# A change to a kernel

A Trainium2 kernel in raw Bass. Each change is traced through the code before it is run; then its result is given, and at the end why.

## The inputs

From the reference program:

~~~python
D_MODEL = 1024
BATCH = 1
SEQ = 256
DEPTH = 2
GRID_W = 64
N_MIXERS = 4
GROUP_WIDTH = D_MODEL // N_MIXERS
HEAD_DIM = 64
Q_BLOCK = 128
EPS = 1e-6
NA_HEADS = GROUP_WIDTH // HEAD_DIM
NA_WIN_ROWS = 8
NA_WIN_COLS = 16
DIFF_HEADS = GROUP_WIDTH // HEAD_DIM
DIFF_QK_DIM = HEAD_DIM // 2
DIFF_V_DIM = HEAD_DIM
GQA_HEADS = GROUP_WIDTH // HEAD_DIM
GQA_KV_HEADS = GQA_HEADS // 2
ROPE_THETA = 10000.0
MLA_HEADS = GROUP_WIDTH // HEAD_DIM
MLA_Q_LORA = GROUP_WIDTH
MLA_KV_LORA = GROUP_WIDTH // 2
MLA_NOPE_DIM = HEAD_DIM
MLA_ROPE_DIM = HEAD_DIM // 2
MLA_V_DIM = HEAD_DIM
D_FF = -(-8 * D_MODEL // (3 * 256)) * 256
IN_SIZES = (
    NA_HEADS * HEAD_DIM, NA_HEADS * HEAD_DIM, NA_HEADS * HEAD_DIM,
    DIFF_HEADS * 2 * DIFF_QK_DIM, DIFF_HEADS * 2 * DIFF_QK_DIM, DIFF_HEADS * DIFF_V_DIM,
    GQA_HEADS * HEAD_DIM, GQA_KV_HEADS * HEAD_DIM, GQA_KV_HEADS * HEAD_DIM,
    MLA_Q_LORA, MLA_KV_LORA, MLA_ROPE_DIM,
)
IN_WIDTH = sum(IN_SIZES)
DEPTH_2 = 4
def setup_inputs(seed=0):
    out = dict(first_inputs(seed))
    for name, value in second_inputs(seed + 1).items():
        if name != "x":
            out[name + "_2"] = value
    return out
def setup_inputs(seed=0):
    import zlib
    import numpy as np
    out = dict(_drawn_inputs(seed))
    spreads = {}
    factors = {'diff_lambda_q2': 3.659,
     'gqa_q_norm': 7.432,
     'gqa_k_norm': 7.125,
     'mla_q_norm': 6.372,
     'mla_kv_norm': 3.713,
     'ada_b_2': 2.767,
     'norm_gain_2': 3.075,
     'swa_sinks_2': 8.0,
     'gla_b_gate_2': 8.0,
     'gla_head_norm_2': 8.0}
    for name, (base, spread) in spreads.items():
        noise = np.random.default_rng([zlib.crc32(name.encode()), seed]).standard_normal(out[name].shape)
        drawn = base * np.exp(spread * noise) if base else spread * noise
        out[name] = __import__('jax').numpy.asarray(drawn.astype(out[name].dtype))
    for name, factor in factors.items():
        out[name] = (out[name] * factor).astype(out[name].dtype)
    return out
~~~

## The kernel

This version passes the check below. Parts that the changes do not touch are left out, as marked.

~~~python
import math
from contextlib import ExitStack
import numpy as np
import concourse.bass as bass
from concourse import mybir
P = 128
D = 1024
SEQ = 256
NT = SEQ // P
KT = D // P
HD = 64
DFF = 2816
# ... lines 13 to 36 left out
class Plan:
# ... lines 38 to 56 left out
        return self.unit_end.get(h, (None, None))
    def score(self, h):
        return self.begin.get(h)
    def transpose(self, h):
        return self.begin.get(h - 2)
# ... lines 62 to 68 stand in the diff
SWA = Plan([4] * 6, [2] * 8 + [1] * 15 + [2, 2, 1, 2, 2], range(6, 22), [11, 13, 15, 17, 20, 21, 23, 25],
           "00 01 10 02 03 11 12 13", [2, 4, 6, 8, 13, 17, 20, 24], 16)
GLA = Plan([4] * 13, [3, 4, 1] + [1] * 60, [], [45, 46, 49, 50, 52, 53, 55, 57], "00 10 01 11 02 12 03 13")
GLA_LEVEL = {16: 0, 18: 1, 22: 2, 26: 3, 30: 4, 34: 5, 38: 6}
GLA_STATE = {39: 1, 40: 2, 41: 3}
# ... lines 74 to 88 left out
def build(nc, wts, ada, ada_b, x_in, c_row, rel_bias, col1, row1, gain_mix, gain_ffn, col2, row2,
# ... lines 90 to 93 left out
    with ctx:
        def sb(name, shape, dt=f32):
            return ctx.enter_context(nc.sbuf_tensor(name, shape, dt))
        def sem(name):
            return ctx.enter_context(nc.semaphore(name))
# ... lines 99 to 103 left out
        cvec = sb("cvec", [P, D])
# ... lines 105 to 108 left out
        x = sb("x", [P, NT, D])
        rows = sb("rows", [P, NT, D])
        gain = sb("gain", [P, D])
# ... lines 112 to 148 left out
        psu = ctx.enter_context(nc.psum_tensor("psu", [P, 2, 512], f32))
        pso = ctx.enter_context(nc.psum_tensor("pso", [P, 512], f32))
        psm = ctx.enter_context(nc.psum_tensor("psm", [P, 512], f32))
        psy = ctx.enter_context(nc.psum_tensor("psy", [P, 4, 512], f32))
        ps8 = psy[:].rearrange("p b (c n) -> p (b c) n", c=2)
        psy2 = psy[:].rearrange("p (t b) n -> p t (b n)", t=NT)
        dfq, dfk, dfv, naq = (w(512 * i, 512) for i in range(4))
        mcq, gqr, gqT, mv = (w(512 * i, 512) for i in range(4, 8))
# ... lines 157 to 162 left out
        scratch = rows[:].rearrange("p t n -> p (t n)")
# ... lines 164 to 189 left out
        bank_free = sem("bank_free")
# ... lines 191 to 216 left out
        o_evac = sem("o_evac")
# ... lines 218 to 221 left out
        gq_tr = sem("gq_tr")
        gq_lam = sem("gq_lam")
        gqa_ready = sem("gqa_ready")
# ... lines 225 to 322 left out
        def _(sp):
# ... lines 324 to 353 left out
            for t in range(NT):
                sp.wait_ge(out_ready, t + 1)
                sp.dma_start(out[:, t], rows[:, t]).then_inc(stored, 16)
# ... lines 357 to 367 left out
        def _(pool):
# ... lines 369 to 372 left out
            for l in range(DEPTH1):
# ... lines 374 to 377 left out
                if l == 0:
                    pool.wait_ge(h_ready, 8)
                    pool.dma_start(cvec[:], c_row[0].partition_broadcast(P)).then_inc(c_loaded, 16)
                    pool.wait_ge(bank_free, 2)
# ... lines 382 to 397 left out
            pool.wait_ge(o_evac, item0[0] + 16)
# ... lines 399 to 403 left out
            for g4 in range(4):
                pool.dma_start(ada_raw[:, g4 // 2, g4 % 2 * D:(g4 % 2 + 1) * D],
                               fox_rows[g4 * D:(g4 + 1) * D].partition_broadcast(P)).then_inc(fox_row[g4], 16)
# ... lines 407 to 423 left out
            pool.dma_start(nab[:, 0:D], final_gain[0].partition_broadcast(P)).then_inc(gain_loaded, 16)
        mm = nc.tensor.matmul
        def pe_unit_cols(pe, c, bank, n=2):
# ... lines 427 to 491 left out
        def pe_in_quarter(pe, l, c, j, part, b0, kind, q):
# ... lines 493 to 495 left out
            if part == 0:
                pe.wait_ge(lo_done, unit_no(l, c) + 1)
                pe.wait_ge(bank_free, b0 + j - 1)
# ... lines 499 to 506 left out
        def pe_turn(pe, g, m, bank=1):
# ... lines 508 to 512 left out
        def pe_slab_quarter(pe, l, c, s, part, g, first_t=0):
# ... lines 514 to 524 left out
            for ff, half in chunks:
                cols = slice(ff * 1024 + half * 512, ff * 1024 + half * 512 + 512)
                for j, (h, b) in enumerate(((ahi, whi[:, k]), (alo, whi[:, k]), (ahi, wlo[:, k]))):
                    last = mm(psy[:, 2 * t + half, :], h[:, (2 * s + ff) % 4, toks], b[:, cols],
# ... lines 529 to 534 left out
        def act_turn(act, l, c, m, g, bank=1):
# ... lines 536 to 538 left out
            nc.scalar.copy(ahi[:, m % 4], psu[:, bank, 0:SEQ]).then_inc(m_hi, 1)
        def dve_turn(dve, m, g, bank=1):
            dve.wait_ge(m_hi, 8 * g + m + 1)
            nc.vector.tensor_tensor(alo[:, m % 4], psu[:, bank, 0:SEQ], ahi[:, m % 4].bitcast(f32), ALU.subtract).then_inc(m_lo, 1)
        def pe_norm(pe, m, q):
            def turned(kt, t):
                return mm(ps8[:, kt, t * P:(t + 1) * P], x[:, t, kt * P:(kt + 1) * P], rows[:, t, 0:P],
# ... lines 546 to 554 left out
        def pe_ffn(pe, l, c0, n, bo, par):
            def gu(c, i, f, bank):
                pe.wait_ge(lo_done, unit_no(l, c, i) + 1)
                pe.wait_ge(bank_free, bo + f - 1)
                pe_unit_cols(pe, c, bank).then_inc(unit_mm, 1)
            def dn(c, i, s, aslot, last_step=False):
# ... lines 561 to 565 left out
                for t, half, ff in chunks:
                    toks = slice(t * P, t * P + P)
                    cols = slice(ff * 1024 + half * 512, ff * 1024 + half * 512 + 512)
                    for j, (h, b) in enumerate(((ahi, whi[:, k]), (alo, whi[:, k]), (ahi, wlo[:, k]))):
                        last = mm(psy[:, 2 * t + half, :], h[:, aslot + ff, toks], b[:, cols],
# ... lines 571 to 575 left out
            pe.wait_ge(bank_free, bo)
            pe_lead_cols(pe, l, c0, (par, 1 - par), 2 * n + 1)
            for b in range(4):
                mm(fold(psy[:, b, :], 4, P), zeros[:], zeros[:].unsqueeze(1).to_broadcast([P, 4, P]),
# ... lines 580 to 587 left out
        def score_at(plan, k):
            return psy[:, 2] if plan.joint[k] and k % 2 == 1 else psu[:, 0]
# ... lines 590 to 594 left out
        def pe_begin(pe, I0, items, plan, h, first):
# ... lines 596 to 606 left out
            if k is not None and (k % 2 == 0 or not plan.joint[k]):
                heads = items[k:k + 2] if plan.joint[k] else items[k:k + 1]
                if k >= 1:
                    pe.wait_ge(max_ready if items[k - 1]["table"] is not None else p_ready, I0 + k)
                for it in heads:
                    if it["pre"] is not None:
                        pe.wait_ge(*it["pre"])
# ... lines 614 to 621 left out
        def pe_value(pe, I0, items, plan, h):
            k = plan.value(h)
            if k is not None:
                it = items[k]
                pe.wait_ge(pt_ready, I0 + k + 1)
                if k >= 1:
                    pe.wait_ge(o_evac, I0 + k)
                if it["vpre"] is not None:
                    pe.wait_ge(*it["vpre"])
                for t, kc, at in blocks(it):
                    last = mm(psm[:, t * HD:(t + 1) * HD], probT[:, k % 2, at:at + P],
                              it["v"][kc], start=(kc == 0), stop=(kc == 1 or at == P))
                last.then_inc(o_done, 1)
        def pe_mix_turn(pe, I0, plan, h, g):
            m = plan.turn.get(h)
            if m is not None:
                pe.wait_ge(o_evac, I0 + 2 * m + 2)
                pe_turn(pe, g, m)
# ... lines 640 to 649 stand in the diff
            if k is not None:
                act.wait_ge(t_done, I0 + k + 1)
                if k >= 2:
                    act.wait_ge(o_done, I0 + k - 1)
                lo = spans(items[k])[0].start
                nc.scalar.copy(probT[:, k % 2, lo:], pso[:, lo:]).then_inc(pt_ready, 1)
        def act_exp(act, I0, items, plan, h):
            k = plan.score(h)
            if k is not None:
                it = items[k]
                act.wait_ge(max_ready, I0 + k + 1)
                plain = it["table"] is None
# ... lines 662 to 666 left out
                for t, span in enumerate(spans(it)):
                    last = nc.scalar.activation(prob[:, k % 2, span], src[:, span], ACT.Exp, bias=nmax[:, k % 4, t:t + 1],
                                                scale=1.0 if plain else -1.0,
                                                accum_out=psum_[:, k % 4, t:t + 1])
                last.then_inc(p_ready, 1)
        def dve_divide(dve, I0, it, k):
# ... lines 673 to 678 left out
            if it["pair"] == 1:
                nc.vector.tensor_scalar(rsum[:, k % 4], rsum[:, k % 4], lamt[:, 4:5], None, ALU.mult)
                nc.vector.drain()
            o = rows[:, :, it["col"]:it["col"] + HD]
            dst = fold(h32[:, 0, 0:P], NT, HD) if it["pair"] == 1 else o
            last = nc.vector.tensor_tensor(dst, fold(psm[:, 0:P], NT, HD), rsum[:, k % 4].unsqueeze(2).to_broadcast([P, NT, HD]),
                                           ALU.mult)
            if it["pair"] == 1:
                nc.vector.drain()
                last = nc.vector.tensor_tensor(o, o, dst, ALU.subtract)
            last.then_inc(o_evac, 1)
        def dve_negated(dve, I0, it, k, src):
            dve.wait_ge(s_done, I0 + k + 1)
            if it["table"] is None:
# ... lines 693 to 697 left out
            for t, span in enumerate(spans(it)):
                last = nc.vector.tensor_tensor_reduce(prob[:, k % 2, span], src[:, span], it["table"](t), -it["slope"],
# ... lines 700 to 735 left out
        def act_mean(t, half, src, junk, sums, to):
            first = nc.scalar.activation(junk, src, ACT.Square, accum_out=sums)
            nc.scalar.drain()
            if half == 0:
                nc.scalar.activation(mean[:, t:t + 1], sums, ACT.Identity, bias=epsc[:], scale=1.0 / D)
                return first, None
            return first, nc.scalar.activation(to, sums, ACT.Sqrt, bias=mean[:, t:t + 1], scale=1.0 / D)
        CHUNKS = ((0,), (1,), (2, 3), (4, 5), (6, 7))
        def act_sums(act, m):
            for t in range(NT):
                if t == 0 and m <= 2 * DEPTH1:
# ... lines 747 to 750 left out
                    nc.scalar.activation(rows[:, t], x[:, t], ACT.Square, accum_out=ss[:, 2 * t:2 * t + 1])
                    nc.scalar.drain()
                    nc.scalar.activation(sd[:, t:t + 1], ss[:, 2 * t:2 * t + 1], ACT.Sqrt, bias=epsc[:], scale=1.0 / D).then_inc(std_ready, 1)
                    continue
                for half in range(2):
# ... lines 756 to 760 left out
                    _, last = act_mean(t, half, x[:, t, cols], rows[:, t, cols], ss[:, 2 * t + half:2 * t + half + 1], sd[:, t:t + 1])
                last.then_inc(std_ready, 1)
        def act_norm(act, q, scale, bias, between=None):
            for ks in CHUNKS:
                act.wait_ge(tr_done, 8 * q + ks[-1] // 2 * 2 + 2)
                for k in ks:
                    nc.scalar.activation(hw[:, k], ps8[:, k], ACT.Identity, scale=scale[:, k:k + 1],
# ... lines 768 to 792 left out
        def dve_scale(dve, m, t):
# ... lines 794 to 796 left out
            nc.vector.tensor_scalar(rows[:, t, 0:P], ident[:], rs[:, t:t + 1], None, ALU.mult).then_inc(xn_ready, 1)
# ... lines 798 to 807 left out
        def act_post(act, m, l, c):
            for t in range(NT):
                for half in range(2):
                    b = 2 * t + half
                    wait_y(act, m, b, l, c)
                    first, last = act_mean(t, half, psy[:, b], w(3072, 512), ss[:, b:b + 1], sd[:, 2 + t:3 + t])
                    first.then_inc(ysq_ready, 1)
                last.then_inc(ystd_ready, 1)
        def dve_post(dve, m, l, c):
            dve_lo(dve, l, c, quarters=(0, 2))
            dve.wait_ge(gain_loaded, 16 * (m + 1))
            def gained(b):
                cols = slice(b % 2 * 512, b % 2 * 512 + 512)
                dve.wait_ge(ysq_ready, 4 * m + b + 1)
                nc.vector.tensor_tensor(rows[:, b // 2, cols], psy[:, b], gain[:, cols], ALU.mult)
            def update(t):
# ... lines 824 to 826 left out
                for half in range(2):
                    cols = slice(half * 512, half * 512 + 512)
                    nc.vector.scalar_tensor_tensor(out=x[:, t, cols], in0=rows[:, t, cols], scalar=rs[:, 2 + t:3 + t],
# ... lines 830 to 836 left out
        def act_ffn(act, l, c0, n, par):
            def silu(c, i, f, bank):
# ... lines 839 to 841 left out
                nc.scalar.activation(sg[:, bank], psu[:, bank, 0:SEQ], ACT.Silu).then_inc(silu_done, 1)
            act_table(ACT.Silu)
            for f, bank in ((0, par), (1, 1 - par)):
                act.wait_ge(unit_mm, unit_no(l, c0 + f) + 1)
                nc.scalar.activation(sg[:, bank], psu[:, bank, 0:SEQ], ACT.Silu).then_inc(silu_done, 1)
# ... lines 847 to 856 left out
        def dve_ada(dve, a, s, half):
            dve.wait_ge(ada_loaded[half], 16 * (a * STEPS + s + 1))
            for j in range(2):
                tile = ada_raw[:, half, j * D:(j + 1) * D]
# ... lines 861 to 871 left out
        def dve_ffn(dve, l, c0, n, par, a):
            def activations(f, bank, aslot):
                dve.wait_ge(silu_done, n * NF + f + 1)
                nc.vector.tensor_tensor(a32[:, bank], sg[:, bank], psu[:, bank, SEQ:2 * SEQ], ALU.mult).then_inc(bank_free, 1)
# ... lines 876 to 895 left out
        def pe_gate(pe, n, which):
            if which == 0:
                pe.wait_ge(ada_done, STEPS * (n + 1))
            for j in range(KT):
                o = (pso if j < 4 else psm)[:, (j % 4) * P:(j % 4 + 1) * P]
                col = 16 + 24 * which + j
                last = mm(o, mod[:, n, col:col + 1].to_broadcast([P, P]), ident[:], start=True, stop=True)
            last.then_inc(gate_mm, 1)
        def act_gate(act, n, which):
            act.wait_ge(gate_mm, 2 * n + which + 1)
            act.wait_ge(x_ready, 4 + 4 * (2 * (DEPTH1 + n) + which))
            nc.scalar.copy(gain[:, 0:512], pso[:])
            nc.scalar.copy(gain[:, 512:1024], psm[:]).then_inc(gate_bcast, 1)
        def dve_gated(dve, n, which, c):
            dve.wait_ge(gate_bcast, 2 * n + which + 1)
            for t in range(NT):
                for half in range(2):
                    cols = slice(half * 512, half * 512 + 512)
                    wait_y(dve, 2 * (DEPTH1 + n) + which, 2 * t + half, DEPTH1, c)
                    nc.vector.tensor_tensor(rows[:, t, cols], psy[:, 2 * t + half], gain[:, cols], ALU.mult)
                    nc.vector.drain()
                    nc.vector.tensor_tensor(x[:, t, cols], x[:, t, cols], rows[:, t, cols], ALU.add).then_inc(x_ready, 1)
        def dve_columns(dve, n, which):
            nc.vector.scalar_tensor_tensor(out=acol[:, 8 * which:8 * which + 8], in0=mod[:, n, 8 + 24 * which:16 + 24 * which],
                                           scalar=1.0, in1=pcol2[:, 16 * n + 8 * which:16 * n + 8 * which + 8],
                                           op0=ALU.add, op1=ALU.mult).then_inc(acol_ready, 1)
        def item(q, k, v, col, sink=None, nsink=None, pair=None, causal=False, pre=None, vpre=None, table=None, tpre=None, slope=1.0):
            return dict(q=q, k=k, v=v, col=col, sink=sink, nsink=nsink, pair=pair, causal=causal, pre=pre, vpre=vpre,
                        table=table, tpre=tpre, slope=slope)
        def na_table(h):
            return lambda t: fold(nab[:], NT, 4, SEQ)[:, t, h]
        def distance_table(t):
# ... lines 928 to 932 left out
            return lambda t: nab[:, h * P:(h + 1) * P] if t == 0 else ada_raw[:, h // 8, h % 8 * SEQ:(h % 8 + 1) * SEQ]
        def heads1(l):
            out, b0 = [], l * 32
            for c in range(2):
                for kv in range(2):
# ... lines 938 to 951 stand in the diff
                out.append(item(naq[ps, c:c + SEQ], nak[ps, c:c + SEQ],
                                [nav[:, kc * 256 + h * HD:kc * 256 + (h + 1) * HD] for kc in range(2)],
                                512 + h * HD, table=na_table(h), tpre=(na_ready, l + 1),
                                pre=(bank_free, b0 + 9), vpre=(bank_free, b0 + 10)))
            for h in range(4):
# ... lines 957 to 963 stand in the diff
                if t == 0:
                    pe.wait_ge(ml_h, 3 * l + 3)
                    pe.wait_ge(lo_done, unit_no(l, C1_SMALL) + 1)
                ks, toks = part_of(C1_SMALL), slice(t * P, t * P + P)
                for o, kts, base, width in (((psy[:, 2, 0:384] if t == 0 else psu[:, 1, 0:384]), (0, 1), 0, 384),
                                            ((psy[:, 3, :] if t == 0 else psm[:]), (2,), 768, 512)):
# ... lines 970 to 976 left out
            def quarter(j, part):
# ... lines 978 to 980 left out
                if j >= 11:
                    if j == 11 and part in (0, 2):
                        pe.wait_ge(bank_free, b0 + 10)
# ... lines 984 to 989 left out
                if u == 9:
                    pe_lead_quarter(pe, l, j, j, part, "rows", 2 * l, 160)
                else:
                    pe_in_quarter(pe, l, j, at, part, b0, "cols" if u in COLS1 else "rows", 2 * l)
            for h in range(MIX.slots):
# ... lines 995 to 999 left out
                if h == 5:
                    pe.wait_ge(ml_norm, l + 1)
                    for t in range(NT):
                        for k in range(2):
                            nc.tensor.transpose(psy[:, 2, k * SEQ + t * P:k * SEQ + (t + 1) * P],
                                                mcq[:, t * 256 + k * P:t * 256 + (k + 1) * P], ident[:])
                        last = nc.tensor.transpose(psy[:, 3, t * P:(t + 1) * P], mckv[:, t * 160:t * 160 + P], ident[:])
                    last.then_inc(ml_tr, 1)
                if h == 11:
                    pe.wait_ge(gq_rope, l + 1)
                    pe.wait_ge(ml_evac, l + 1)
                    for t in range(NT):
                        for k in range(2):
                            nc.tensor.transpose(psy[:, 2, k * SEQ + t * P:k * SEQ + (t + 1) * P],
                                                gqr[:, t * 256 + k * P:t * 256 + (k + 1) * P], ident[:])
                        last = nc.tensor.transpose(psy[:, 3, t * P:(t + 1) * P], gkr[:, t * P:(t + 1) * P], ident[:])
                    last.then_inc(gq_tr, 1)
                if h in (17, 18, 19, 20):
                    if h == 17:
                        pe.wait_ge(ml_rope, l + 1)
                        pe.wait_ge(gqa_ready, l + 1)
# ... lines 1021 to 1023 left out
                    for hd in (h0, h0 + 1):
                        for t in range(NT):
                            last = nc.tensor.transpose(psy[0:96, 3, hd % 2 * SEQ + t * P:hd % 2 * SEQ + (t + 1) * P],
# ... lines 1027 to 1029 left out
        def act_mix1(act, l):
            I0, items = l * 20, heads1(l)
            dst = {0: (naq, HD ** -0.5), 1: (nak, 1.0), 2: (nav, 1.0), 4: (dfk, 1.0), 5: (dfv, 1.0), 6: (gqr, 1.0), 8: (mcq, 1.0)}
            def evac(j):
                act.wait_ge(unit_mm, unit_no(l, j) + 1)
                if j == C1_SMALL:
                    for t in range(NT):
                        q, kv = (psy[:, 2, 0:384], psy[:, 3]) if t == 0 else (psu[:, 1, 0:384], psm[:])
                        nc.scalar.activation(qf[:, t * 384:(t + 1) * 384], q, ACT.Copy, scale=96 ** -0.5)
                        nc.scalar.copy(fold(kcat, NT, 4, 96)[:, t, :, 0:HD], fold(kv, 4, P)[:, :, 0:HD])
                        last = nc.scalar.copy(fold(mv, NT, 4, HD)[:, t], fold(kv, 4, P)[:, :, HD:P])
                    last.then_inc(ml_evac, 1)
                    return
                u, src = W_IN1[j], psy[:, (j - (j > C1_SMALL)) % 2]
                if u == 3:
                    for c in range(2):
                        last = nc.scalar.activation(dfq[:, c * SEQ:(c + 1) * SEQ], src[:, c * SEQ:(c + 1) * SEQ], ACT.Identity,
                                                    scale=dscale[:, c:c + 1], bias=zcol[:])
                    last.then_inc(bank_free, 1)
                elif u == 7:
                    nc.scalar.copy(fold(gkr, NT, P), fold(src, NT, 256)[:, :, 0:P])
                    nc.scalar.copy(fold(gv, NT, P), fold(src, NT, 256)[:, :, P:256]).then_inc(bank_free, 1)
                elif u == 9:
                    nc.scalar.copy(mckv, src[:, 0:320]).then_inc(bank_free, 1)
                else:
                    nc.scalar.activation(dst[u][0], src, ACT.Copy, scale=dst[u][1]).then_inc(bank_free, 1)
            for h in range(MIX.slots):
# ... lines 1057 to 1063 left out
                if h == 2:
# ... lines 1065 to 1070 left out
                    nc.scalar.activation(sd[:, 0:2], ss[:, 0:2], ACT.Sqrt, bias=epsc[:], scale=1.0 / 256)
                    nc.scalar.activation(sd[:, 2:4], ss[:, 2:4], ACT.Sqrt, bias=epsc[:], scale=1.0 / 128).then_inc(ml_std, 1)
                if h == 5:
                    act.wait_ge(ml_tr, l + 1)
                    for k in range(3):
                        if k == 2:
                            act.wait_ge(ml_h, 3 * l + 1)
                        src = psy[:, 2 + k // 2, k % 2 * SEQ:(k % 2 + 1) * SEQ]
                        nc.scalar.activation(h32[:, k % 2], src, ACT.Identity, scale=pcol[:, l, 16 + k:17 + k], bias=zcol[:])
                        nc.scalar.drain()
                        nc.scalar.copy(ahi[:, k], h32[:, k % 2]).then_inc(ml_hi, 1)
                if h == 7:
                    act.wait_ge(gq_sum, l + 1)
                    nc.scalar.activation(gs[:, 1, 0:12], gs[:, 0, 0:12], ACT.Sqrt, bias=epsc[:], scale=1.0 / HD).then_inc(gq_std, 1)
                    nc.scalar.activation(lamt[:, 2:4], lamt[:, 0:2], ACT.Exp).then_inc(gq_lam, 1)
                if h == 8 and l == 0:
                    act.wait_ge(c_loaded, 16)
                    nc.scalar.activation(cvec[:], cvec[:], ACT.Silu).then_inc(c_ready, 1)
                    act_table(ACT.Exp)
                if h == 11:
                    act.wait_ge(gq_tr, l + 1)
                    nc.scalar.activation(gqT, psy[:, 2], ACT.Copy, scale=HD ** -0.5)
                    nc.scalar.copy(gkT, psy[:, 3, 0:SEQ]).then_inc(gqa_ready, 1)
                if h in (17, 18, 19, 20):
# ... lines 1095 to 1101 stand in the diff
                if h in MIX.turn:
                    act_turn(act, l, C1_O, MIX.turn[h], l)
                if h == 33:
                    act_table(ACT.Sqrt)
                if j is not None and j < 14:
                    act_hi(act, l, j + SPLIT)
        def dve_mix1(dve, l):
# ... lines 1109 to 1119 left out
            def head_sums():
                dve.wait_ge(bank_free, l * 32 + 4)
# ... lines 1122 to 1128 left out
                nc.vector.tensor_reduce(out=gs[:, 0, 0:8], in_=fold(qs, 8, HD), op=ALU.add, axis=AX.X)
                nc.vector.tensor_reduce(out=gs[:, 0, 8:12], in_=fold(ks, 4, HD), op=ALU.add, axis=AX.X)
                nc.vector.tensor_reduce(out=lamt[:, 0:2], in_=fold(scratch[:, 1536:1600], 2, 32), op=ALU.add,
                                        axis=AX.X).then_inc(gq_sum, 1)
            def head_norm():
# ... lines 1134 to 1136 left out
                for src, n, at in ((gqr, 8, 0), (gkr, 4, 8)):
                    v = fold(src, n, HD)
                    nc.vector.tensor_tensor(v, v, gs[:, 2, at:at + n].unsqueeze(2).to_broadcast([P, n, HD]), ALU.mult)
                nc.vector.drain()
                for src, n, gn in ((gqr, 8, "gq"), (gkr, 4, "gk")):
                    v = fold(src, n, HD)
                    nc.vector.tensor_tensor(v, v, prow[:, ROW1[gn][0]:ROW1[gn][1]].unsqueeze(1).to_broadcast([P, n, HD]), ALU.mult)
# ... lines 1144 to 1153 left out
            def latent_rope():
# ... lines 1155 to 1167 left out
                    a, b = slice(16 * i, 16 * i + 16), slice(16 - 16 * i, 32 - 16 * i)
                    nc.vector.tensor_tensor(kv_[:, :, a], kr[:, :, b], ms[:, :, a], ALU.mult)
                nc.vector.drain()
                nc.vector.tensor_tensor(qr, u, v, ALU.add)
                nc.vector.tensor_tensor(kr, ku, kv_, ALU.add)
# ... lines 1173 to 1179 stand in the diff
                nc.vector.drain()
                nc.vector.tensor_tensor(fold(sq, NT, 256), dh, dh, ALU.mult)
                nc.vector.tensor_scalar(gain64, prow[:, 0:64], prow[:, 321:322], None, ALU.mult)
                nc.vector.drain()
                nc.vector.tensor_reduce(out=gs[:, 0, 0:8], in_=fold(sq, 8, HD), op=ALU.add, axis=AX.X).then_inc(sub_sum, 1)
            def sub_norm():
# ... lines 1186 to 1188 left out
                nc.vector.tensor_tensor(dh4, dh4, fold(gs[:, 2, 0:8], NT, 4).unsqueeze(3).to_broadcast([P, NT, 4, HD]), ALU.mult)
                nc.vector.drain()
                nc.vector.tensor_tensor(dh4, dh4, gain64.unsqueeze(1).unsqueeze(1).to_broadcast([P, NT, 4, HD]),
                                        ALU.mult).then_inc(mix_ready, 1)
            for h in range(MIX.slots):
# ... lines 1194 to 1200 left out
                if h == 7:
                    head_sums()
                if h == 8:
                    head_norm()
                if h == 9:
# ... lines 1206 to 1214 stand in the diff
                if h in (16, 20):
                    if h == 16:
                        dve.wait_ge(pool_loads, 16 * 3)
                        dve.wait_ge(c_ready, 1)
                    dve_ada(dve, l, 0, (h - 16) // 4)
# ... lines 1220 to 1222 left out
        def heads_swa(n):
            out = []
            sidx = n // 3
            for ch in range(8):
                for half in range(2):
# ... lines 1228 to 1231 left out
                    out.append(item(s_qT[ps, ch * SEQ:(ch + 1) * SEQ],
                                    s_kT[ps, (ch // 4) * SEQ:(ch // 4 + 1) * SEQ],
                                    [s_vv[:, kc * 256 + kvh * HD:kc * 256 + (kvh + 1) * HD] for kc in range(2)],
                                    len(out) * HD, table=window_table, sink=prow2[:, at:at + 1], nsink=nsink[:, at:at + 1],
                                    causal=True, pre=(swa_evac, 5 * sidx + 2 + ch // 2)))
            return out
        f_qT, f_kT, f_v = w(0, 2048), w(2048, 2048), w(4096, 2048)
        def heads_fox(b0):
            out = []
            for h in range(16):
                ps, c = slice(64 * (h % 2), 64 * (h % 2) + 64), (h // 2) * SEQ
                out.append(item(f_qT[ps, c:c + SEQ], f_kT[ps, c:c + SEQ],
                                [f_v[:, kc * D + h * HD:kc * D + (h + 1) * HD] for kc in range(2)], h * HD,
                                table=forget_table(h), tpre=(fox_tab, h // 4 + 1), causal=True,
                                pre=(bank_free, b0 + 3 + 3 * (h // 4)), vpre=(bank_free, b0 + 4 + 3 * (h // 4))))
# ... lines 1247 to 1252 left out
        def g_bank(t, h):
            return psu[:, h // 2] if t == 0 else (pso, psm)[h // 2]
# ... lines 1255 to 1267 left out
        def pe_swa(pe, n, c0, b0):
            s5, I0, g = 5 * (n // 3), item0[n], DEPTH1 + n
            items = heads_swa(n)
            def heads(r):
# ... lines 1272 to 1274 left out
                for c in range(2):
                    for t in range(NT):
                        last = nc.tensor.transpose(psy[:, 3, c * SEQ + t * P:c * SEQ + (t + 1) * P],
                                                   s_roped[:, r % 2, t * 256 + c * P:t * 256 + (c + 1) * P], ident[:])
                last.then_inc(swa_tr, 1)
            for h in range(SWA.slots):
                for i, (j, part) in enumerate(SWA.quarters[h]):
                    if j < 6:
                        pe_in_quarter(pe, DEPTH1, c0 + j, j, part, b0, "rows", 2 * g)
                    else:
                        if j == 6 and part in (0, 2):
                            pe.wait_ge(bank_free, b0 + 6)
# ... lines 1287 to 1296 left out
        def pe_fox(pe, n, c0, b0):
            I0, g = item0[n], DEPTH1 + n
            items = heads_fox(b0)
            for h in range(FOX.slots):
                for i, (j, part) in enumerate(FOX.quarters[h]):
                    if j == 0:
                        pe_lead_quarter(pe, DEPTH1, c0, 0, part, "cols", 2 * g, 16)
                    elif j < 13:
                        pe_in_quarter(pe, DEPTH1, c0 + j, j, part, b0, "cols" if j % 3 != 0 else "rows", 2 * g)
                    else:
                        if j == 13 and part in (0, 2):
                            pe.wait_ge(fox_ce, 1)
                            pe.wait_ge(bank_free, b0 + (12 if part == 0 else 13))
# ... lines 1310 to 1316 left out
                if h == 4:
                    pe.wait_ge(fox_c, 1)
                    for t in range(NT):
                        last = nc.tensor.transpose(psy[:, 2, t * 16:(t + 1) * 16], f_c[:, t * P:(t + 1) * P], ident[0:16, 0:16])
                    last.then_inc(fox_tr, 1)
        def pe_gla(pe, n, c0, b0):
# ... lines 1323 to 1326 left out
            for h in range(GLA.slots):
                for j, part in GLA.quarters[h]:
                    if j == 0:
                        pe_lead_quarter(pe, DEPTH1, c0, 0, part, "cols", 2 * g, 16)
                    elif j < 13:
                        pe_in_quarter(pe, DEPTH1, c0 + j, j, part, b0, "cols" if j < 5 else "rows", 2 * g)
                    else:
                        if j == 13 and part == 2:
                            pe.wait_ge(bank_free, b0 + 13)
                        pe_slab_quarter(pe, DEPTH1, c0 + 13, j - 13, part, g, 1 if j == 13 else 0)
                if h == 4:
                    pe.wait_ge(bank_free, b0 + 1)
# ... lines 1339 to 1352 left out
                if h in GLA_LEVEL:
                    lv = GLA_LEVEL[h]
                    if lv == 0:
                        pe.wait_ge(bank_free, b0 + 5)
# ... lines 1357 to 1372 left out
                if h in (32, 33, 36):
                    c = {32: 0, 33: 1, 36: 2}[h]
                    if c == 0:
                        pe.wait_ge(g_kr, 1)
                        pe.wait_ge(bank_free, b0 + 9)
# ... lines 1378 to 1408 left out
        def act_swa(act, n, c0, b0):
# ... lines 1410 to 1412 left out
            def evac(j):
                act.wait_ge(unit_mm, unit_no(DEPTH1, c0 + j) + 1)
                src = psy[:, j % 2]
                if j == 2:
                    nc.scalar.copy(s_vv, src).then_inc(bank_free, 1)
                else:
# ... lines 1419 to 1421 left out
                    nc.scalar.activation(s_raw[:, r % 2], src, ACT.Copy, scale=1.0 if r == 0 else HD ** -0.5).then_inc(bank_free, 1)
            for h in range(SWA.slots):
# ... lines 1424 to 1430 left out
                if h in SWA_HEADS:
                    r = SWA_HEADS[h]
                    act.wait_ge(swa_tr, s5 + r + 1)
                    nc.scalar.copy(s_kT if r == 0 else s_qT[:, (r - 1) * 512:r * 512], psy[:, 3]).then_inc(swa_evac, 1)
# ... lines 1435 to 1440 left out
        def act_fox(act, n, c0, b0):
            I0, g = item0[n], DEPTH1 + n
            items = heads_fox(b0)
            for h in range(FOX.slots):
# ... lines 1445 to 1447 left out
                if j is not None and 1 <= j < 13:
                    act.wait_ge(unit_mm, unit_no(DEPTH1, c0 + j) + 1)
                    grp, which = (j - 1) // 3, (j - 1) % 3
                    src = psy[:, j % 2]
                    if which == 0:
                        nc.scalar.activation(f_qT[:, grp * 512:(grp + 1) * 512], src, ACT.Copy, scale=HD ** -0.5).then_inc(bank_free, 1)
                    elif which == 1:
                        nc.scalar.copy(f_kT[:, grp * 512:(grp + 1) * 512], src).then_inc(bank_free, 1)
                    else:
                        dst = fold(f_v, NT, D)[:, :, grp * 256:(grp + 1) * 256]
                        nc.scalar.copy(dst, fold(src, NT, 256)).then_inc(bank_free, 1)
# ... lines 1459 to 1462 left out
                if h == 0:
                    act.wait_ge(bank_free, b0 + 1)
# ... lines 1465 to 1470 left out
                if h == 4:
                    act.wait_ge(fox_tr, 1)
                    nc.scalar.copy(lcq, psy[:, 2, 0:32]).then_inc(fox_ce, 1)
                if j is not None and j < 16:
                    act_hi(act, DEPTH1, c0 + j + SPLIT)
        def act_gla(act, n, c0, b0):
            g = DEPTH1 + n
            def evac(j):
# ... lines 1479 to 1494 left out
                last.then_inc(bank_free, 1)
# ... lines 1496 to 1498 left out
            for h in range(GLA.slots):
# ... lines 1500 to 1525 left out
                if h == 21:
                    act.wait_ge(g_kt, 1)
                    nc.scalar.copy(fold(g_krow, 2, 512), psu[:]).then_inc(g_kr, 1)
                if h == 40:
                    act.wait_ge(bank_free, b0 + 11)
# ... lines 1531 to 1534 left out
                if h in (43, 44):
# ... lines 1536 to 1543 left out
                    nc.scalar.activation(gs[:, 1, 4 * hp:4 * hp + 4], gs[:, 0, 4 * hp:4 * hp + 4], ACT.Sqrt, bias=epsc[:],
                                         scale=1.0 / 256).then_inc(g_std, 1)
# ... lines 1546 to 1551 left out
        def dve_swa(dve, n, c0, b0):
# ... lines 1553 to 1555 left out
            for h in range(SWA.slots):
                dve_steps(dve, I0, items, SWA, h, g)
                if h in SWA_ROPE:
                    r = SWA_ROPE[h]
                    nc.vector.drain()
                    dve.wait_ge(bank_free, b0 + (r + 1 if r < 2 else r + 2))
# ... lines 1562 to 1569 left out
        def dve_fox(dve, n, c0, b0):
            I0, g = item0[n], DEPTH1 + n
            items = heads_fox(b0)
            for h in range(FOX.slots):
                dve_steps(dve, I0, items, FOX, h, g)
                if h == 0:
                    dve.wait_ge(unit_mm, unit_no(DEPTH1, c0) + 1)
                    nc.vector.tensor_scalar(f_x, psy[0:16, 0, 0:SEQ], pcol2[0:16, 16 * DEPTH2:16 * DEPTH2 + 1], None,
                                            ALU.add).then_inc(bank_free, 1)
# ... lines 1579 to 1589 left out
        def dve_gla(dve, n, c0, b0):
# ... lines 1591 to 1632 left out
            for h in range(GLA.slots):
# ... lines 1634 to 1651 left out
                if h == 16:
                    dve.wait_ge(g_dex, 1)
                    dve.wait_ge(bank_free, b0 + 5)
# ... lines 1655 to 1684 left out
                if h == 43:
                    dve.wait_ge(bank_free, b0 + 12)
# ... lines 1687 to 1692 left out
                if h == 47:
                    roots(1)
                    head_rows(2)
                    dve.wait_ge(bank_free, b0 + 13)
# ... lines 1697 to 1759 left out
        def _(dve):
# ... lines 1761 to 1784 left out
            for n in range(DEPTH2):
# ... lines 1786 to 1795 left out
                for which, end, ahead in ((0, c0 + nin + 3, c0 + nin + 5), (1, c0 + nin + 4 + FFN_UNITS - 1, c0 + nin + 4 + FFN_UNITS + 1)):
                    m = 2 * g + which + 1
                    dve_gated(dve, n, which, end)
                    if m == 2 * (DEPTH1 + DEPTH2):
                        break
                    dve_columns(dve, n + which, 1 - which)
# ... lines 1802 to 1805 left out
                    if which == 0:
# ... lines 1807 to 1811 left out
            for t in range(NT):
# ... lines 1813 to 1815 left out
                nc.vector.scalar_tensor_tensor(out=rows[:, t], in0=x[:, t], scalar=rs[:, t:t + 1], in1=nab[:, 0:D],
                                               op0=ALU.mult, op1=ALU.mult).then_inc(out_ready, 1)
def _unit(a):
    k, n = a.shape[0] // P, a.shape[1]
    u = np.zeros((P, UNIT), np.float32)
    u[:, :k * n] = a.reshape(k, P, n).transpose(1, 0, 2).reshape(P, k * n)
    return u
def _cols(v):
    return v.reshape(-1, P).T
# ... lines 1825 to 1835 left out
def _slabs(w_o):
    return [_unit(w_o[s * 256:(s + 1) * 256]) for s in range(4)]
def _weights(a):
    units = []
    for l in range(DEPTH1):
        win = a["w_in"][l]
        q = win[:, 1536:1792].reshape(D, 4, HD)[:, [0, 2, 1, 3]].reshape(D, 256)
        win = np.concatenate([win[:, :1536], q, win[:, 1792:]], 1)
        columns = _column_units(win)
        small = np.zeros((P, UNIT), np.float32)
# ... lines 1846 to 1853 stand in the diff
        i = seen[kind]
        seen[kind] += 1
        win, w_o = a[f"{kind}_w_in_2"][i], a[f"{kind}_w_o_2"][i]
        if kind == "swa":
            order = [(2 * (c // 4) + half) * 4 + c % 4 for c in range(8) for half in range(2)]
            q = win[:, :D].reshape(D, 16, HD)[:, order].reshape(D, D)
            units += _column_units(np.concatenate([win[:, D:D + 256], q[:, 0:256], win[:, D + 256:], q[:, 256:]], 1))
            w_o = w_o.reshape(16, HD, D)[order].reshape(D, D)
# ... lines 1862 to 1864 left out
        else:
            columns = _column_units(win)
            units += [columns[12]] + [columns[4 * which + grp] for grp in range(4) for which in range(3)]
        units += _slabs(w_o) + _ffn_units(a["ffn_w_gu_2"][n], a["ffn_w_down_2"][n])
    return np.stack(units)
def _constants():
    tok = np.arange(SEQ)
    def by_tile(t):
        return t.reshape(NT, P, -1).transpose(1, 0, 2).reshape(P, -1).astype(np.float32)
    def pair(t):
# ... lines 1875 to 1888 left out
    sc, ss_ = (np.tile(v, (1, 4)) for v in turn(tok, HD, 150000.0))
# ... lines 1890 to 1898 left out
    c2 = np.concatenate([by_tile(sc), by_tile(ss_), pair(causal), pair(window), same & (s <= t),
# ... lines 1900 to 1902 left out
def layout(a):
    c1, c2 = _constants()
    ada = a["ada_w_2"].reshape(4, D, 24, 2, P).transpose(0, 2, 4, 3, 1).reshape(96, P, UNIT)
# ... lines 1906 to 1911 left out
    col2 = np.concatenate([_cols(a["norm_gain_2"][n, i]) for n in range(DEPTH2) for i in range(2)]
                          + [np.pad(a["fox_b_f_2"].reshape(16, 1), ((0, P - 16), (0, 0)))], 1)
    row2 = np.concatenate([a["swa_sinks_2"].reshape(-1), a["gla_head_norm_2"].reshape(-1)])
    x = a["x"][0].reshape(NT, P, D).transpose(1, 0, 2)
    return {
        "wts": _weights(a), "ada": ada, "ada_b": _cols(a["ada_b_2"]).reshape(P, 4, 48), "x_in": x, "c_row": a["c_2"],
        "rel_bias": a["na_rel_bias"], "col1": col1, "row1": row1, "gain_mix": a["post_mix_norm"],
        "gain_ffn": a["post_ffn_norm"], "col2": col2, "row2": row2, "gate_w": a["gla_w_gate_up_2"][0],
        "gate_b": a["gla_b_gate_2"], "final_gain": a["final_norm_2"].reshape(1, D), "ident_in": np.eye(P, dtype=np.float32),
        "cst1": c1, "cst2": c2,
    }
def kernel(**inputs):
# ... lines 1924 to 1928 left out
    out = nc.dram_tensor("out", (P, NT, D), mybir.dt.float32, kind="ExternalOutput").ap()
    build(nc, **args, out=out)
    r = run_bass_kernel_spmd(nc, [arrays], core_ids=[0])
    return r.results[0]["out"].transpose(1, 0, 2).reshape(1, SEQ, D)
~~~

## The check

Each version is built for the chip and then run in the instruction-level simulator with its race detector on. The run must end, and the outputs must be finite and agree with the reference within bounds. A version can fail by a data race, a semaphore race, a deadlock, NaN or inf, wrong values, a read of memory that it has not written, or a refusal by the build. The simulator fills memory that was never written with NaN and refuses most reads of bytes that still belong to an earlier tile.

## Change 1, to the kernel above

~~~diff
--- before.py
+++ after.py
@@ -62,7 +62,7 @@
     def value(self, h):
         return self.begin.get(h - 3)
 MIX = Plan([2 if u is None else 4 for u in W_IN1], [3, 3, 2] + [2] * 11 + [1] * 20 + [2] * 4, range(12, 32),
-           [17, 19, 28, 29, 30, 31, 33, 35], "00 01 10 02 03 11 12 13",
+           [24, 25, 28, 29, 30, 31, 33, 35], "00 01 10 02 03 11 12 13",
            [2, 3, 5, 7, 10, 11, 13, 14, 18, 22, 26, 30, 34], 24)
 FOX = Plan([4] * 13, [3, 4, 1] + [2] * 30, [9, 10, 11, 12, 13, 14, 15, 16, 17, 18, 19, 20, 23, 24, 25, 26],
            [14, 16, 18, 20, 26, 27, 28, 30], "00 01 10 11 02 12 03 13", None, 23)
@@ -640,10 +640,10 @@
         def pe_mix1_turn(pe, l, I0, h):
             m = MIX.turn.get(h)
             if m is not None:
-                if m in (2, 3):
+                if m < 2:
                     pe.wait_ge(mix_ready, l + 1)
                 else:
-                    pe.wait_ge(o_evac, I0 + (2 * m + 2 if m < 2 else 2 * m + 6))
+                    pe.wait_ge(o_evac, I0 + 2 * m + 6)
                 pe_turn(pe, l, m)
         def act_copy(act, I0, items, plan, h):
             k = plan.transpose(h)
@@ -938,14 +938,14 @@
                     ps = slice(64 * kv, 64 * kv + 64)
                     out.append(item(gqT[ps, c * SEQ:(c + 1) * SEQ], gkT[ps, :],
                                     [gv[:, kc * P + kv * HD:kc * P + (kv + 1) * HD] for kc in range(2)],
-                                    (2 * c + kv) * HD, pre=(gqa_ready, l + 1), vpre=(bank_free, b0 + 4)))
+                                    256 + (2 * c + kv) * HD, pre=(gqa_ready, l + 1), vpre=(bank_free, b0 + 4)))
             for h in range(4):
                 for which in range(2):
                     p0, c = 64 * (h % 2) + 32 * which, (h // 2) * SEQ
                     ps = slice(p0, p0 + 32)
                     out.append(item(dfq[ps, c:c + SEQ], dfk[ps, c:c + SEQ],
                                     [dfv[:, kc * 256 + h * HD:kc * 256 + (h + 1) * HD] for kc in range(2)],
-                                    256 + h * HD, table=distance_table, slope=2.0 ** (-8.0 * (h + 1) / 4), pair=which,
+                                    h * HD, table=distance_table, slope=2.0 ** (-8.0 * (h + 1) / 4), pair=which,
                                     pre=(bank_free, b0 + 6), vpre=(bank_free, b0 + 7)))
             for h in range(4):
                 ps, c = slice(64 * (h % 2), 64 * (h % 2) + 64), (h // 2) * SEQ
@@ -957,7 +957,7 @@
                 out.append(item(qcT[0:96, h * SEQ:(h + 1) * SEQ], kcT[0:96, h * SEQ:(h + 1) * SEQ],
                                 [mv[:, kc * 256 + h * HD:kc * 256 + (h + 1) * HD] for kc in range(2)],
                                 768 + h * HD, pre=(ml_cev, 4 * l + 4), vpre=(ml_evac, l + 1)))
-            return out
+            return out[4:12] + out[0:4] + out[12:]
         def pe_mix1(pe, l):
             I0, b0, items = l * 20, l * 32, heads1(l)
             def small(t):
@@ -1095,7 +1095,7 @@
                     act.wait_ge(ml_ctr, 4 * l + h - 16)
                     to, h0 = qcT if h < 19 else kcT, (h - 17) % 2 * 2
                     nc.scalar.copy(to[0:96, h0 * SEQ:(h0 + 2) * SEQ], psy[0:96, 3]).then_inc(ml_cev, 1)
-                if h == 27:
+                if h == 22:
                     act.wait_ge(sub_sum, l + 1)
                     nc.scalar.activation(gs[:, 1, 0:8], gs[:, 0, 0:8], ACT.Sqrt, bias=epsc[:], scale=1.0 / HD).then_inc(sub_std, 1)
                     act_table(ACT.Exp)
@@ -1173,7 +1173,7 @@
                 nc.vector.drain()
                 nc.vector.tensor_copy(fold(kcat, NT, 4, 96)[:, :, :, 64:96],
                                       kr.unsqueeze(2).to_broadcast([P, NT, 4, 32])).then_inc(ml_rope, 1)
-            dh = rows[:, :, 256:512]
+            dh = rows[:, :, 0:256]
             dh4 = dh.rearrange("p t (h d) -> p t h d", h=4)
             sq, gain64 = qf[:, 0:512], qf[:, 512:512 + HD]
             def sub_sums():
@@ -1206,9 +1206,9 @@
                     head_rope()
                 if h == 15:
                     latent_rope()
-                if h == 26:
+                if h == 22:
                     sub_sums()
-                if h == 27:
+                if h == 23:
                     sub_norm()
                 if h in MIX.lo:
                     dve_lo(dve, l, MIX.lo[h] + SPLIT)
@@ -1846,8 +1846,8 @@
         small[:, :768] = a["mla_w_uq"][l].reshape(2, P, 384).transpose(1, 0, 2).reshape(P, 768)
         small[:, 768:1280] = a["mla_w_ukv"][l]
         units += [small if u is None else columns[u] for u in W_IN1]
-        w_o = a["w_o"][l].reshape(4, 256, D)[[2, 1, 0, 3]]
-        w_o[0] = w_o[0].reshape(4, HD, D)[[0, 2, 1, 3]].reshape(256, D)
+        w_o = a["w_o"][l].reshape(4, 256, D)[[1, 2, 0, 3]]
+        w_o[1] = w_o[1].reshape(4, HD, D)[[0, 2, 1, 3]].reshape(256, D)
         units += _slabs(w_o.reshape(D, D)) + _ffn_units(a["ffn_w_gate_up"][l], a["ffn_w_down"][l])
     seen = {"swa": 0, "gla": 0, "fox": 0}
     for n, kind in enumerate(KINDS2):
~~~

### Trace

1. The hunks, in order.
   - `MIX` turns 0 and 1 move from slots 17 and 19 to 24 and 25.
   - `pe_mix1_turn`: turns 0 and 1 wait on `mix_ready`; the rest wait on `o_evac` at `I0 + 2*m + 6`.
   - GQA heads write `rows` columns 256 to 511; differential heads write 0 to 255.
   - `heads1` returns differential (items 0 to 7), GQA (8 to 11), then the two unmoved groups.
   - ACT takes the sub-norm root at slot 22 (was 27).
   - `dh` becomes `rows[:, :, 0:256]`.
   - DVE runs `sub_sums` at 22 and `sub_norm` at 23 (were 26 and 27).
   - `w_o` slab order becomes `[1, 2, 0, 3]`, with the head permutation on slab 1.

2. Turns and counts. Turn m transposes columns 128m onward. Turns 0 and 1 cover the differential columns, and `mix_ready` comes from the last multiply of `sub_norm`. Turn 2 needs items 8 and 9: the count is I0+10, which is 2*2+6. Turn 3 gives I0+12, turn 4 gives I0+14 (items 12 and 13) and turn 7 gives I0+20. Every count matches the new order.

3. Weights. Slab 0 must be group 1 (differential), slab 1 group 2 (GQA), slab 2 group 0 and slab 3 group 3. `[[1, 2, 0, 3]]` gives that. The GQA list runs over c then kv, and its permutation `[0, 2, 1, 3]` now sits on `w_o[1]`. The values are consistent.

4. Sub-norm timing. Items start at slots 12 to 31, so item 7 starts at 19 and its value product is at 19+3 = 22. The old last differential item 11 started at 23, with its value at 26 and `sub_sums` at 26, so the offset is kept. Could ACT at slot 22, waiting for `sub_sum`, hold back something DVE needs first? `pe_value` of item 7 needs the ACT copy at slot 21, since `transpose(h)` is h-2. The later ACT work in slot 22 is after the block, and DVE's `dve_lo` at 22 also follows `sub_sums`. No cycle appears. `sq` overwrites `qf` at slot 22, whose PE reads are the transposes around 17 to 20; DVE must first divide item 7, produced by PE at slot 22, so those reads are finished. The temporary `h32[:, 0, 0:P]` is now used from slot 16; its printed earlier users are around slot 5.

5. Score banks at the seams. `score_at` gives `psu[:, 0]` to even items and `psy[:, 2]` to odd joint items. At item 8 PE waits `max_ready` at I0+8, because item 7 has a table and DVE is the PSUM reader. At item 12 it waits `p_ready` at I0+12, because item 11 is plain and ACT reads last. Both moved group sizes are even, so pairs stay homogeneous. These seams hold.

6. Operands of the first differential items. Their `pre` is `(bank_free, b0 + 6)` and `vpre` is `(bank_free, b0 + 7)`. Quarters by slot are 3, 3, 2, then 2 each: 26 by the end of slot 11 and 30 by slot 13. The 11 input units hold 42 quarters with the two-quarter small one; four slabs of 4 make the total 58, matching the plan. PE waits `ml_evac` before its slot 11 transposes, so the small unit lies within the first 26. The other 24 quarters are six full units, so count b0+6 is reached by evacuations no later than slot 11. No deadlock arises, and `dfq` and `dfk` are guarded.

7. What else did the first item's old `pre` guard? At slot 11 PE fills `psy[:, 2, k * SEQ + ...]` with transposes of `gqr`, and `last.then_inc(gq_tr, 1)`. ACT at slot 11 waits `gq_tr`, then runs `nc.scalar.activation(gqT, psy[:, 2], ...)` and `nc.scalar.copy(gkT, ...).then_inc(gqa_ready, 1)`. At slot 12 PE begins item 0. If joint, it also scores item 1, into `psy[:, 2]`. Formerly item 0 carried `pre=(gqa_ready, l + 1)`, so the ACT read was complete. Now items 0 and 1 carry only `bank_free` b0+6.

8. Is item 0 joint? The plan's constructor is left out. The last arguments 24, 16 and 23 fit slot bounds: in `SWA`, input units take 24 quarters, ending in slot 15, and the bound is 16; in `MIX`, 42 quarters end in slot 25 and the bound is 24. Read so, item 0, at slot 12, is joint.

9. Does `bank_free` at b0+6 cover the `gqT` read? In `act_mix1` the call of `evac` can only stand in lines 1057 to 1063, ahead of the `if h == 11` block. The sixth evacuation is therefore issued before `gqT` is read, and its increment says nothing about that read. The slot 12 quarter of unit 7 passes `at` = 6 and waits b0+5, which is weaker.

10. Does `lo_done` cover it? `act_hi(act, l, j + SPLIT)` at the end of slot 11 does follow the `gqT` read. With `SPLIT` equal to 1, unit 7 would depend on it. But `MIX.lo` is 2, 3, 5, 7, 10, 11, 13, ...; a `SPLIT` of 2 or more puts unit 7 at slot 11 or earlier. Its high part is then made when unit 5 or an earlier one ended, before the `gqT` read. With 1 it would be entry 6, at slot 13, after DVE needs item 0's scores from slot 12, which would block the passing code. This route gives no order.

11. The next PE wait on `gqa_ready` is at `h == 17`, or item 8 at slot 20, both too late. The value product of item 0 is at slot 15, also after the score write. PE's slot 12 matmul into bank 2 of `psy` and ACT's read of the same bank and quadrants are unordered. The Trainium skill's PSUM page says a TensorE write and a ScalarE access to one bank and quadrant need a semaphore; the hardware does not arbitrate. The quarters PE runs in between only give time, not an order.

12. Weighing. Counts, columns, weights and the sub-norm block close. The fault met first is the lost `gqa_ready` wait before item 1's scores overwrite `psy[:, 2]`. It rests on the joint reading and on no hidden wait in `pe_begin` (lines 596 to 606 and 614 to 621, and its `first` argument, are left out). The forecast is a data race on that bank.

Verdict before the run: it fails with a data race (chance of passing: 27 in 100).

### Result

The version failed with a data race.

~~~text
PsumBankConflict: PSUM bank conflict (core 0): PE WRITE(psy) and the earlier Activation READ(psy) both use PSUM bank 6, partitions 0-31, and nothing orders them: the earlier instruction is Activation instruction #61 and engine PE is only synchronized with Activation instructions through #60.
Prior Instruction I-9358 : ACT Activation wait:S[gq_tr]>=1 out=[dt.float32@work_set+3072:[[10560, 128], [1, 512]]] in=[dt.float32@psy_set+1024:[[2048, 128], [1, 512]], 0, 0.125, 0] func=ActivationFunctionType.Copy 
Current Instruction I-1360 :  PE Matmult out=[dt.float32@psy_set+1024:[[2048, 128], [1, 256]]] in=[dt.float32@work_set+338432:[[10560, 32], [1, 256]], dt.float32@work_set+337920:[[10560, 32], [1, 128]]] start_tensor_calc=True stop_tensor_calc=True tile_size=(32, 128) tile_position=(32, 0) 
~~~

## Trying a fix

Step 7 found it, and step 11 the missing order: I-9358 is ACT's `gqT` copy, its instruction #61, and I-1360 is item 1's score (rows from 32) into `psy[:, 2]`. The repair tried here restores the `gqa_ready` wait there, beside item 0's `bank_free` wait.

~~~diff
--- before.py
+++ after.py
@@ -947,5 +947,6 @@
                                     [dfv[:, kc * 256 + h * HD:kc * 256 + (h + 1) * HD] for kc in range(2)],
                                     h * HD, table=distance_table, slope=2.0 ** (-8.0 * (h + 1) / 4), pair=which,
-                                    pre=(bank_free, b0 + 6), vpre=(bank_free, b0 + 7)))
+                                    pre=(gqa_ready, l + 1) if h == 0 and which == 1 else (bank_free, b0 + 6),
+                                    vpre=(bank_free, b0 + 7)))
             for h in range(4):
                 ps, c = slice(64 * (h % 2), 64 * (h % 2) + 64), (h // 2) * SEQ
~~~

Items 0 and 1 begin jointly, and `pe_begin` waits on both `pre` entries before the scores: `bank_free` for `dfq` and `dfk`, then `gqa_ready`, which follows the `gqT` read. The wait stands where the old first item had it, so a new deadlock is unlikely. What remains is a second fault hidden behind this one, in left-out waits on `prob`, `h32` or the tables now that the differential items come first. Chance of passing: 78 in 100.

The patched version passed the check.

The run bears out the cause: with the `gqa_ready` wait back, the race is gone and no second fault showed (the patched version was not run on a chip). The patch cures the fault and undoes no line of the change. It gives up an overlap: item 0 writes `psu[:, 0]`, but its scores now wait for the ACT copies too. The wait could also stand in `pe_mix1`, before the slot 12 scores.

## Why change 1 failed

The deciding rule is the message's, and the Trainium skill's PSUM page states it too: a TensorE write and a ScalarE read of one bank and quadrant need an order between them. Before the change the first item's `pre=(gqa_ready, l + 1)` gave it, although it was written for that item's own operands. On a chip an overlap raises `PSUM_COLLISION` and can return wrong data (not run).

The trace in hindsight. Steps 7 to 11 decided it. Recounted: 3+3+2+9*2 = 26 quarters by slot 11 and 58-16 = 42 input quarters; item 7's value product at 19+3 = 22, item 0's at 12+3 = 15; turn 2 waits for I0+10; `MIX.lo` has slot 11 at entry 5. Step 8 inferred jointness from the bound 24 with the constructor left out; steps 9 and 10 placed `evac` and took `SPLIT` as more than 1 by inference. The message settles these doubts as far as needed: item 1 does write the bank, and no hidden wait in `pe_begin` orders that write after the read. The patched version passed, so no second fault that the check can see lay behind the first.

To carry over. When work is reordered and its waits move with it, list what each moved wait also protected besides its own operands, here the ACT read of the PSUM bank that the next joint score overwrites. Then check that some wait still orders each of these before the access that now comes first.
